# A change to a kernel

A Trainium2 kernel in Tile. Each change is traced through the code before it is run; then its result is given, and at the end why.

## The inputs

From the reference program:

~~~python
D_MODEL = 1024
BATCH = 1
SEQ = 256
DEPTH = 2
GRID_W = 64
CTX_LEN = 256
EPS = 1e-6
MIX_W = D_MODEL
S5_W = D_MODEL // 4
S5_GROUP = 16
S5_GROUPS = S5_W // S5_GROUP
S5_STATE = 64
MLA_V = 64
MLA_W = D_MODEL // 2
MLA_HEADS = MLA_W // MLA_V
MLA_NOPE = 64
MLA_ROPE = 32
MLA_Q_RANK = 384
MLA_KV_RANK = 256
MLA_SCALE = 1.0 / math.sqrt(MLA_NOPE + MLA_ROPE)
ROPE_BASE = 10000.0
Q_BLOCK = 128
HY_W = D_MODEL // 4
HY_ORDER = 2
HY_POS_EMB = 33
HY_FILTER_W = 64
HY_MIN_DECAY = math.log(1e-2) / 1.5
HY_MAX_DECAY = math.log(1e-2) / 0.3
P_IN = S5_W + MLA_Q_RANK + MLA_KV_RANK + MLA_ROPE + 3 * HY_W
MOE_GROUPS = 4
MOE_PER_GROUP = 8
MOE_EXPERTS = MOE_GROUPS * MOE_PER_GROUP
MOE_TOP_K = 2
MOE_HIDDEN = 512
MOE_BLOCK = 256
kernel_name = 'hybrid_s5_mla_hyena_hmoe_diffusion'
~~~

The reference program's inputs, by name, type and shape:

~~~text
x: float32 [1, 256, 1024]
c: float32 [1, 1024]
ctx: float32 [1, 256, 1024]
c_ctx: float32 [1024]
ada_w: float32 [2, 1024, 6144]
ada_b: float32 [2, 6144]
norm1_g: float32 [2, 1024]
norm2_g: float32 [2, 1024]
w_in: float32 [2, 1024, 1696]
s5_lambda_re: float32 [2, 2, 16, 64]
s5_lambda_im: float32 [2, 2, 16, 64]
s5_log_dt: float32 [2, 2, 16]
s5_b_re: float32 [2, 2, 16, 64, 16]
s5_b_im: float32 [2, 2, 16, 64, 16]
s5_c_re: float32 [2, 2, 16, 16, 64]
s5_c_im: float32 [2, 2, 16, 16, 64]
s5_d: float32 [2, 256]
s5_glu_w: float32 [2, 256, 256]
mla_q_norm_g: float32 [2, 384]
mla_kv_norm_g: float32 [2, 256]
mla_w_uq: float32 [2, 384, 768]
mla_w_ukv: float32 [2, 256, 1024]
hy_short_w: float32 [2, 3, 768]
hy_short_b: float32 [2, 768]
hy_f_w1: float32 [2, 33, 64]
hy_f_b1: float32 [2, 64]
hy_f_w2: float32 [2, 64, 64]
hy_f_b2: float32 [2, 64]
hy_f_w3: float32 [2, 64, 1024]
hy_f_b3: float32 [2, 1024]
hy_f_freq: float32 [2, 2, 64]
hy_bias: float32 [2, 2, 256]
mix_norm_g: float32 [2, 1024]
w_out: float32 [2, 1024, 1024]
moe_w_group: float32 [2, 1024, 4]
moe_w_expert: float32 [2, 1024, 32]
moe_w1: float32 [2, 32, 1024, 512]
moe_w3: float32 [2, 32, 1024, 512]
moe_w2: float32 [2, 32, 512, 1024]
final_g: float32 [1024]
~~~

## The kernel

This version passes the check below. Parts that the changes do not touch are left out, as marked.

~~~python
import math
from contextlib import ExitStack
import numpy as np
import concourse.bass as bass
import concourse.tile as tile
from concourse import mybir
F32 = mybir.dt.float32
F32R = mybir.dt.float32r
BF = mybir.dt.bfloat16
I32 = mybir.dt.int32
AF = mybir.ActivationFunctionType
OP = mybir.AluOpType
AX = mybir.AxisListType
D = 1024
NT = 512
NS = 256
KD = 8
# ... lines 18 to 20 left out
NE = 32
CAP = 64
MAGIC = 12582912.0
INV2PI = 1.0 / (2.0 * math.pi)
C1 = 6.28125
C2 = 2.0 * math.pi - 6.28125
# ... lines 27 to 32 stand in the diff
def seg(s):
    return slice(s * NS, (s + 1) * NS)
def weave(*gens):
    gens = [g if isinstance(g, tuple) else (g, 1) for g in gens]
    while gens:
        left = []
        for g, n in gens:
            for _ in range(n):
                if next(g, gens) is gens:
                    break
            else:
                left.append((g, n))
        gens = left
def build(tc, A, dbg=None):
# ... lines 47 to 50 left out
    pool = ctx.enter_context(tc.tile_pool(name="pages", bufs=NPAGE))
    PS = [None]
    cnt = [0]
    stage = ["z"]
    def uid(n):
        cnt[0] += 1
        return f"{stage[0]}{n}_{cnt[0]}"
    def cons(shape, dt=F32, tag=None):
        t = uid(tag or "c")
        return cpool.tile(shape, dt, name=t, tag=t)
    def bank(p=128, n=512, side=False):
        tag = "pd" if side == 2 else ("pa" if side and NBANK[1] else "ps")
        return PS[0].tile([p, n], F32, name=uid("b"), tag=tag, bufs=NBANK[("ps", "pa", "pd").index(tag)])
    def page(dt=F32):
        return pool.tile([128, 1024], dt, name=uid("pg"), tag="pg")
    def halves():
        rest = []
        def half(dt=F32):
            if not rest:
                p = page()
                rest.extend((p[:, 512:1024], p[:, 0:512]))
            t = rest.pop()
            return t if dt is F32 else t.bitcast(dt)
        return half
    def load(src, p=128, dt=F32):
        t = page(dt)
        n = 1
        for k in src.shape[1:]:
            n *= k
        d = t[:p, :n]
        nc.sync.dma_start(d if dt is F32 else d.bitcast(F32), src.rearrange("p a b -> p (a b)") if len(src.shape) == 3 else src)
        return t
    def act(out, in_, f, **kw):
        nc.scalar.activation(out, in_, f, **kw)
    def copy(j, out, in_):
        (nc.vector.tensor_copy if j % 2 else nc.scalar.copy)(out, in_)
# ... lines 87 to 91 left out
    ident = cons([128, 128], tag="ident")
    nc.sync.dma_start(ident, A["ident"])
    chps, mods, A1s, A2s = [], [], [], []
    for i in range(2):
        chps.append(cons([128, CP_W], tag="chp"))
        mods.append(cons([128, 48, 2], tag="mod"))
        A1s.append(cons([128, KD, 2], tag="A1"))
        A2s.append(cons([128, KD, 2], tag="A2"))
# ... lines 100 to 103 left out
    hpi = cons([128, 1], tag="hpi")
# ... lines 105 to 107 left out
    xT = cons([128, KD, NT], tag="xT")
# ... lines 109 to 114 left out
        half = halves()
# ... lines 116 to 139 left out
    def rstd_of(tiles, nch, n=NT, on_pe=False, side=False):
        half = halves()
        nt = n // 128
# ... lines 143 to 174 left out
    def sin_reduced(k, x):
        nc.vector.tensor_scalar(k, x, INV2PI, MAGIC, op0=OP.mult, op1=OP.add)
        nc.vector.tensor_scalar(k, k, MAGIC, None, op0=OP.subtract)
# ... lines 178 to 286 stand in the diff
                pr_, pi_ = (T[:, j].rearrange("p e g -> p g e")[:, gs, :, None].to_broadcast([128, 4, 8, 16]) for j in range(2))
                mr_, mi_ = (m[:, gs, None, :].to_broadcast([128, 4, 8, 16]) for m in M)
                def v4(t):
                    return t.rearrange("p (g e h) -> p g e h", g=4, h=16)
                x, y = half(), half()
                dr_, di_ = dst[0][g4], dst[1][g4]
                nc.vector.tensor_mul(v4(dr_), pr_, mr_)
                nc.gpsimd.tensor_mul(v4(x), pi_, mi_)
                nc.vector.tensor_sub(dr_, dr_, x)
                nc.gpsimd.tensor_mul(v4(y), pr_, mi_)
                nc.vector.tensor_mul(v4(di_), pi_, mr_)
                if neg:
                    nc.vector.scalar_tensor_tensor(di_, di_, -1.0, y, op0=OP.mult, op1=OP.subtract)
                else:
                    nc.vector.tensor_add(di_, di_, y)
                yield
        def s5_drive_matrices():
# ... lines 304 to 316 stand in the diff
                    copy(g4, vs, vt)
                    V["T"][ri][g4] = vs
                    yield
# ... lines 320 to 332 stand in the diff
            for n in range(5):
                square(E[:, n + 1], E[:, n])
                unit(E[:, n + 1])
            for _ in range(3):
                nc.vector.tensor_mul(mag, mag, mag)
            yield
            stage[0] = "S5r"
            T = [page(), page()]
# ... lines 341 to 347 left out
            for l in range(1, 6):
                n = 1 << l
                b_r, b_i = (E[:, l, j, :, None].to_broadcast([128, 16, n]) for j in range(2))
                a_r, a_i = Tv[0][:, :, 0:n], Tv[1][:, :, 0:n]
                o_r, o_i = Tv[0][:, :, n:2 * n], Tv[1][:, :, n:2 * n]
# ... lines 353 to 360 left out
            act(rv, mag[:, :, None].to_broadcast([128, 16, 64]), AF.Copy)
            nc.gpsimd.memset(rv[:, :, 0:1], 0.0)
            V["rot"] = T
            V["rho"] = rho
            yield
# ... lines 366 to 383 stand in the diff
            nc.vector.memset(hA[64:65, 256:512], 1.0)
            act(h2, h2, AF.Sin)
            yield
            sk, dk = [], []
            for t in range(2):
                stage[0] = "SPEC"
# ... lines 390 to 396 stand in the diff
                if t == 0:
                    nc.vector.memset(tw[0:1, :], 0.0)
                    nc.vector.tensor_add(tf[0:1, :], tf[0:1, :], hyb)
# ... lines 400 to 402 left out
                sk.append(s_)
                dk.append(tw)
                yield
            hk = halves()
# ... lines 407 to 432 stand in the diff
            p = page()
            t = V["ht"]()
            scaled(t, k, rstd1, A1, 0)
# ... lines 436 to 445 left out
        def ahead(n):
# ... lines 447 to 466 left out
        def s5_chunks(u):
            stage[0] = "S5b"
            half = halves()
            Ut = [half(), half()]
            for t4 in range(2):
                b = bank(side=True)
                for t in range(4):
                    for m in range(2):
                        nc.tensor.matmul(b[64 * m:64 * m + 64, t * 128:(t + 1) * 128], u[m][:, t4 * 4 + t:512:8], ident,
                                         start=True, stop=True, tile_position=(0, 64 * m))
                bv = b.rearrange("p (t g h) -> p g t h", t=4, g=8)
                for g4 in range(2):
                    copy(g4, Ut[g4].rearrange("p (g t h) -> p g t h", g=4, t=8)[:, :, t4 * 4:t4 * 4 + 4, :],
                         bv[:, g4 * 4:g4 * 4 + 4])
            yield
            stage[0] = "S5b"
            U = [half(), half()]
            for g4 in range(2):
                b = bank(side=True)
                for g in range(4):
                    nc.tensor.transpose(b[:, g * 128:(g + 1) * 128], Ut[g4][:, g * 128:(g + 1) * 128], ident)
                copy(g4, U[g4], b)
            V["U"] = U
            yield
# ... lines 491 to 493 left out
        def s5_scan():
            T, rho = V["rot"], V["rho"]
            Sc = V["Sc"] = [page(), page()]
            for g8 in range(2):
# ... lines 498 to 518 left out
                X = [x[:, 0:512], x[:, 512:1024]]
# ... lines 520 to 533 left out
                for ri, op in ((0, OP.subtract), (1, OP.add)):
                    dv = Sc[ri][:, gc].rearrange("p (g s c) -> p g s c", g=8, s=2)
                    gv = G[ri].rearrange("p (g s c) -> p g s c", g=8, s=2)
                    xv = X[ri].rearrange("p (g s c) -> p g s c", g=8, s=2)
# ... lines 538 to 596 stand in the diff
        def s5_readout():
            stage[0] = "S5d"
            half = halves()
            Sc, R = V["Sc"], V["R"]
# ... lines 601 to 643 left out
        def attention_inputs():
# ... lines 645 to 707 left out
        def q_norm():
            stage[0] = "QKV"
            V["cqn"] = normed(V["cq"], CP_QG, rstd_of(V["cq"], 384, nq))
            yield
# ... lines 712 to 778 left out
        def attention():
            kc, qc, vt = V["kc"], V["qc"], V["v"]
            ho = halves()
            for hp in range(4):
# ... lines 783 to 846 left out
                copy(hp, o, ob)
                ymla.append(o)
                yield
        def hyena():
# ... lines 851 to 857 stand in the diff
                for t in range(2):
                    b = bank(n=nq, side=True)
                    for s in range(nsg):
# ... lines 861 to 870 left out
            for o_ in range(2):
                Yr, Yi = [], []
                for r in range(2):
                    stage[0] = "HY"
                    half = halves()
                    X = []
# ... lines 877 to 885 left out
                    a, c_, b_, d_ = (half()[:, 0:nq] for _ in range(4))
# ... lines 887 to 915 left out
        def first_projections(rstd1):
# ... lines 917 to 928 left out
            for m in range(4):
                copy(m, (V["u"] + V["kv"])[m], b4[m])
        def chain(*gens):
            for g in gens:
# ... lines 933 to 952 stand in the diff
        def merged(tl, n, o_):
            stage[0] = "OUT"
            r = rstd_of(tl, n, nq)
# ... lines 956 to 970 left out
        stage[0] = "OUT"
# ... lines 972 to 990 left out
    def moe(i):
        mod, A2 = mods[i], A2s[i]
        s0 = i
        c0 = s0 * NS
        n = NT - c0
        nt = n // 128
        mctx = ExitStack()
        mo = mctx.enter_context(tc.tile_pool(name=f"mo{i}", bufs=1))
        pctx = ExitStack()
        PS[0] = pctx.enter_context(tc.tile_pool(name=f"pp{i}", bufs=1, space=bass.MemoryType.PSUM))
        stage[0] = "ROUT"
        half = halves()
        def keep(shape, dt=F32):
# ... lines 1004 to 1006 left out
        used = [0]
        def sc(*shape):
# ... lines 1009 to 1013 left out
            if len(shape) == 1:
                return t.rearrange("p (t a) -> p t a", t=nt)
            return t.rearrange("p (t a b) -> p t a b", t=nt, a=shape[0])
        rw = page()[:, 0:KD * 36].rearrange("p (k e) -> p k e", k=KD)
# ... lines 1018 to 1024 stand in the diff
            t = half()[:, 0:n]
            scaled(t, k, rstd, A2, s0)
            for s in range(s0, 2):
                c = slice(s * NS - c0, (s + 1) * NS - c0)
# ... lines 1029 to 1110 left out
        nc.vector.tensor_copy(items, nb[0:1, 1, NE - 1:NE])
        aux = keep([128, nt, NE, 4], F32R)
        nc.vector.memset(aux[:, :, :, 3].bitcast(F32), 0.0)
# ... lines 1114 to 1120 stand in the diff
            return mo.tile(shape, dt, name=uid(tag), tag=tag, bufs=bufs)
        def pb(tag, bufs=1, p=128, k=512):
            return px.tile([p, k], F32, name=uid(tag), tag=tag, bufs=bufs)
# ... lines 1124 to 1131 stand in the diff
            act(h_, b[:, 0:256], AF.Silu)
            nc.vector.tensor_mul(h_, h_, b[:, 256:512])
        def turn(h_, hT):
            b = pb("pT")
            for j in range(2):
                nc.tensor.transpose(b[:, j * 128:(j + 1) * 128], h_[:, j * 128:(j + 1) * 128], ident)
            nc.vector.tensor_copy(hT, b[:, 0:256].rearrange("p (a b) -> p a b", a=2))
# ... lines 1139 to 1147 stand in the diff
            for t in range(nt):
                nc.tensor.matmul(b[:, 0:ax.shape[2] * 4], G[t], ax[:, t].rearrange("p e c -> p (e c)"),
                                 start=(t == 0), stop=(t == nt - 1))
            return b
# ... lines 1152 to 1156 left out
        stage[0] = "MOE"
        G_, X_, info_, Y_, GT_ = {}, {}, {}, {}, {}
        def choose(q):
            G_[q] = page(F32R)[:, 0:nt * 4 * CAP].rearrange("p (t e c) -> p t e c", t=nt, e=4)
            nc.vector.tensor_tensor(G_[q], iotaN[:, None, None, 0:CAP].to_broadcast([128, nt, 4, CAP]),
                                    pos[:, :, 4 * q:4 * q + 4, None].to_broadcast([128, nt, 4, CAP]), op=OP.is_equal)
            xp = [page().rearrange("p (e k c) -> p e k c", e=2, k=KD) for _ in range(2)]
# ... lines 1164 to 1170 stand in the diff
                    for j, hs in enumerate((hH, hL)):
                        nc.tensor.matmul(b[:, kk * 256:(kk + 1) * 256], hs[t][:, k * 128:(k + 1) * 128],
                                         G[:, t].rearrange("p e c -> p (e c)"),
                                         start=(t == 0 and j == 0), stop=(t == nt - 1 and j == 1))
            bv = b.rearrange("p (k e c) -> p k e c", k=2, e=4)
            for e in range(4):
# ... lines 1177 to 1183 stand in the diff
            wt = wk([128, 4], "wt", 4)
            for j in range(2):
                own, oth = slice(64 * j, 64 * j + 64), slice(64 - 64 * j, 128 - 64 * j)
# ... lines 1187 to 1190 left out
        def combine(p, ks):
            for k in ks:
                b = pb("pC", 2)[:, 0:n]
# ... lines 1194 to 1199 stand in the diff
                gather(0, k2)
            info(0, 0)
# ... lines 1202 to 1211 stand in the diff
                    gather(q + 1, r4)
                    if r4 == 3:
                        info(q + 1, 0)
                        info(q + 1, 1)
                hT = wk([128, 2, 128], "hT", 1)
# ... lines 1217 to 1223 stand in the diff
                for h in range(2):
                    rows = slice(64 * h, 64 * h + 64)
                    yh = Y_[p][0][64 * r:64 * r + 64, h * 512:(h + 1) * 512]
                    act(yh, b[rows], AF.Copy, scale=wt[rows, r:r + 1])
                    nc.vector.scalar_tensor_tensor(Y_[p][1][64 * r:64 * r + 64, h * 512:(h + 1) * 512], b[rows],
                                                   wt[rows, r:r + 1], yh.bitcast(F32), op0=OP.mult, op1=OP.subtract)
                if p:
                    combine(p - 1, range(4 * r + 2, 4 * r + 4))
# ... lines 1232 to 1238 stand in the diff
        with tc.For_i(0, nc.values_load(items, min_val=0, max_val=2 * NT // CAP), 1):
            nc.vector.tensor_scalar(item, item, 1.0, None, op0=OP.add)
            hv = page()
            le = hv[:, 0:NE]
# ... lines 1243 to 1248 left out
            w13 = [load(A["w13"][i][bass.ds(ev, 1), k].rearrange("a p b -> (a p) b")) for k in range(KD)]
            w2 = [load(A["w2"][i][bass.ds(ev, 1), k].rearrange("a p b -> (a p) b")) for k in range(4)]
# ... lines 1251 to 1265 left out
            ax = wk([128, nt, 4], "ax", 1, F32R)
            af = wk([128, nt, 4], "af", 1)
            nc.vector.tensor_reduce(af[:, :, :, None], av, axis=AX.X, op=OP.add)
            nc.vector.tensor_copy(ax, af)
# ... lines 1270 to 1285 stand in the diff
            nc.vector.tensor_add(inf1[:, 1:2], inf1[:, 2:3], bi1[:, 2:3])
            gt = page().rearrange("p (h c) -> p h c", h=2)
            nc.vector.memset(gt, 0.0)
# ... lines 1289 to 1299 stand in the diff
                bo = pb("pC", 2)[:, 0:n]
                nc.tensor.matmul(bo, yg[:, (k % 4) * 128:(k % 4 + 1) * 128], gt[:, k // 4, 0:n], start=True, stop=True)
                residual(bo, k)
        mctx.close()
# ... lines 1304 to 1321 left out
    stage[0] = "FIN"
    with tc.tile_pool(name="fin", bufs=1) as fin, tc.tile_pool(name="fp", bufs=1, space=bass.MemoryType.PSUM) as PS[0]:
# ... lines 1324 to 1331 left out
def prep(inputs):
# ... lines 1333 to 1369 left out
    ldt = np.broadcast_to(f["s5_log_dt"][..., None], (2, 2, 16, 64))
# ... lines 1371 to 1392 left out
    ang = 2 * np.pi * ((n * fr) % 512) / 512
    Fm = np.concatenate([np.cos(ang), -np.sin(ang)], 1)
# ... lines 1395 to 1398 left out
    IF = np.concatenate([wgt * np.cos(ang.T), -wgt * np.sin(ang.T)], 0)
    IF[256] = (-1.0) ** z(256) / 512
    o["IF"] = c(IF.reshape(4, 128, 256).transpose(1, 0, 2).astype(np.float32))
    rows = np.repeat(z(4), 64).astype(np.float32)
# ... lines 1403 to 1417 left out
_KSCR = (2, 16, 4, 960)
# ... lines 1419 to 1422 left out
    arrays, A = {}, {}
    for name, a in prep(inputs).items():
        arrays["in_" + name] = a
        A[name] = nc.dram_tensor("in_" + name, a.shape, F32, kind="ExternalInput").ap()
    A["out"] = nc.dram_tensor("out_0", (128, KD, NS), F32, kind="ExternalOutput").ap()
    A["kscr"] = nc.dram_tensor("kscr", _KSCR, F32, kind="Internal").ap()
# ... lines 1429 to 1433 left out
~~~

## The check

Each version is built for the chip and then run in the instruction-level simulator with its race detector on. The run must end, and the outputs must be finite and agree with the reference within bounds. A version can fail by a data race, a semaphore race, a deadlock, NaN or inf, wrong values, a read of memory that it has not written, or a refusal by the build. The simulator fills memory that was never written with NaN and refuses most reads of bytes that still belong to an earlier tile. Tile gives a tile its slot at its first write; tiles of one tag take their slots in the order in which the code first writes them, while other ready work may be reordered; a deadlock over slots is found when the kernel is built.

## Change 1, to the kernel above

~~~diff
--- before.py
+++ after.py
@@ -27,6 +27,7 @@
 PI_CLIP = 3.1415925
 BIG = 1.0e30
 NPAGE = 44
+NFIRST, NSTEP, NLAST = 30, 1, 8
 NBANK = (4, 2, 2)
 CP_ADAB, CP_N1, CP_N2, CP_QG, CP_KVG, CP_MIX, CP_SW, CP_SB, CP_D = 0, 48, 56, 64, 67, 69, 77, 95, 101
 CP_W = 105
@@ -178,109 +179,128 @@
         nc.vector.scalar_tensor_tensor(x, k, -C1, x, op0=OP.mult, op1=OP.add)
         nc.vector.scalar_tensor_tensor(x, k, -C2, x, op0=OP.mult, op1=OP.add)
         nc.vector.tensor_scalar(x, x, PI_CLIP, -PI_CLIP, op0=OP.min, op1=OP.max)
-    W_ = {}
-    def loads(i, e, what=(0, 1)):
-        if e < NE:
-            for j in what:
-                W_[i, e, j] = [load(A["w2" if j else "w13"][i, e, k]) for k in range(4 if j else KD)]
-    def mixer(i):
-        chp, mod, A1 = chps[i], mods[i], A1s[i]
-        s0 = i
-        cq0 = s0 * NS
-        nq = NT - cq0
-        nsg = 2 - s0
-        mctx = ExitStack()
-        PS[0] = mctx.enter_context(tc.tile_pool(name=f"ps{i}", bufs=1, space=bass.MemoryType.PSUM))
-        mx = mctx.enter_context(tc.tile_pool(name=f"mx{i}", bufs=1))
+    class Stream:
+        def __init__(self, i):
+            self.src = [A["w13"][i, e, k] if k < KD else A["w2"][i, e, k - KD] for e in range(NE) for k in range(KD + 4)]
+            self.pages, self.used, self.limit = [], 0, 0
+        def pump(self, limit=None):
+            self.limit = self.limit if limit is None else limit
+            while len(self.pages) < min(len(self.src), self.used + self.limit):
+                self.pages.append(load(self.src[len(self.pages)]))
+        def next(self):
+            if self.used:
+                self.pages[self.used - 1] = None
+            self.pump()
+            self.used += 1
+            return self.pages[self.used - 1]
+    def layer_weights(i):
         V = {}
+        chp = chps[i]
+        cut = []
         def small(shape):
-            t = uid("s")
-            return mx.tile(shape, F32, name=t, tag=t)
-        lam = small([128, 3, 16])
-        nc.sync.dma_start(lam, A["s5lam"][i])
-        sp = load(A["s5bc"][i])
-        br, bi, cr, ci = (sp[:, j * 256:(j + 1) * 256].rearrange("p (g h) -> p g h", h=16) for j in range(4))
-        fzd = page()
-        fz, dec = fzd[:, 0:512], fzd[:, 512:1024]
-        nc.sync.dma_start(fz[0:33, 0:256], A["zT"])
-        nc.sync.dma_start(fz[0:33, 256:320], A["fw1"][i])
-        nc.sync.dma_start(fz[0:64, 320:388], A["fw2"][i])
-        nc.sync.dma_start(dec, A["decay"].rearrange("p a b -> p (a b)"))
-        fw3 = load(A["fw3"][i], 65)
-        hyb = small([1, 512])
-        nc.sync.dma_start(hyb, A["hyb"][i])
-        Fm = load(A["F"])
-        if i == 0:
-            for k4 in range(2):
-                nc.sync.dma_start(xT[:, k4 * 4:k4 * 4 + 4], A["xT"][:, k4 * 4:k4 * 4 + 4])
-        stage[0] = "S5a"
-        lre, lim, ldt = lam[:, 0], lam[:, 1], lam[:, 2]
-        z = small([128, 6, 16])
-        dt, ang, mag, kz = z[:, 0], z[:, 1], z[:, 2], z[:, 5]
-        cs, sn = z[:, 3], z[:, 4]
-        act(dt, ldt, AF.Exp)
-        nc.vector.tensor_mul(mag, lre, dt)
-        nc.vector.tensor_mul(ang, lim, dt)
-        act(mag, mag, AF.Exp)
-        sin_reduced(kz, ang)
-        nc.vector.scalar_tensor_tensor(cs, ang, -1.0, ang, op0=OP.mult, op1=OP.max)
-        act(sn, ang, AF.Sin)
-        act(cs, cs, AF.Sin, scale=-1.0, bias=hpi)
-        usq = small([128, 3, 16])
+            n = 1
+            for d_ in shape[1:]:
+                n *= d_
+            if not cut or cut[1] + n > 1024:
+                cut[:] = [page(), 0]
+            t = cut[0][:shape[0], cut[1]:cut[1] + n]
+            cut[1] += n
+            if len(shape) == 2:
+                return t
+            names = "abc"[:len(shape) - 1]
+            return t.rearrange("p (%s) -> p %s" % (" ".join(names), " ".join(names)), **dict(zip(names, shape[1:])))
+        X = {}
+        def start(sbank):
+            stage[0] = "S5a"
+            lam = small([128, 3, 16])
+            nc.sync.dma_start(lam, A["s5lam"][i])
+            sp = load(A["s5bc"][i])
+            br, bi, cr, ci = (sp[:, j * 256:(j + 1) * 256].rearrange("p (g h) -> p g h", h=16) for j in range(4))
+            fzd = page()
+            fz, dec = fzd[:, 0:512], fzd[:, 512:1024]
+            nc.sync.dma_start(fz[0:33, 0:256], A["zT"])
+            nc.sync.dma_start(fz[0:33, 256:320], A["fw1"][i])
+            nc.sync.dma_start(fz[0:64, 320:388], A["fw2"][i])
+            nc.sync.dma_start(dec, A["decay"].rearrange("p a b -> p (a b)"))
+            fw3 = load(A["fw3"][i], 65)
+            hyd = page()
+            hyb = hyd[0:1, 0:512]
+            nc.sync.dma_start(hyb, A["hyb"][i])
+            eye = hyd[:, 512:528]
+            nc.sync.dma_start(eye, A["eye16"])
+            Fm = load(A["F"])
+            X.update(sbank=sbank, lam=lam, br=br, bi=bi, cr=cr, ci=ci, fz=fz, dec=dec, fw3=fw3, hyb=hyb, eye=eye, Fm=Fm)
         def unit(e):
-            nc.vector.tensor_mul(usq[:, 0:2], e, e)
-            nc.vector.tensor_add(usq[:, 2], usq[:, 0], usq[:, 1])
-            nc.vector.tensor_scalar(usq[:, 2], usq[:, 2], -0.5, 1.5, op0=OP.mult, op1=OP.add)
-            nc.vector.tensor_mul(e, e, usq[:, 2:3].to_broadcast([128, 2, 16]))
-        unit(z[:, 3:5])
-        P = small([128, 2, 9, 16])
-        nc.vector.memset(P[:, 0, 0], 1.0)
-        nc.vector.memset(P[:, 1, 0], 0.0)
-        nc.vector.tensor_mul(P[:, 0, 1], mag, cs)
-        nc.vector.tensor_mul(P[:, 1, 1], mag, sn)
-        q = small([128, 6, 16])
-        nc.vector.tensor_mul(q[:, 0], lre, lre)
-        nc.vector.tensor_mul(q[:, 1], lim, lim)
-        nc.vector.tensor_add(q[:, 0], q[:, 0], q[:, 1])
-        nc.vector.reciprocal(q[:, 0], q[:, 0])
-        nc.vector.tensor_scalar(q[:, 1], P[:, 0, 1], -1.0, None, op0=OP.add)
-        nc.vector.tensor_mul(q[:, 2], q[:, 1], lre)
-        nc.vector.tensor_mul(q[:, 3], P[:, 1, 1], lim)
-        nc.vector.tensor_add(q[:, 2], q[:, 2], q[:, 3])
-        nc.vector.tensor_mul(q[:, 2], q[:, 2], q[:, 0])
-        nc.vector.tensor_mul(q[:, 4], P[:, 1, 1], lre)
-        nc.vector.tensor_mul(q[:, 5], q[:, 1], lim)
-        nc.vector.tensor_sub(q[:, 4], q[:, 4], q[:, 5])
-        nc.vector.tensor_mul(q[:, 4], q[:, 4], q[:, 0])
-        qr = q[:, 2, :, None].to_broadcast([128, 16, 16])
-        qi = q[:, 4, :, None].to_broadcast([128, 16, 16])
-        Bt = page()
-        B = Bt[:, 0:512].rearrange("p (r g h) -> p r g h", r=2, g=16)
-        t1 = Bt[:, 512:768].rearrange("p (g h) -> p g h", h=16)
-        nc.vector.tensor_mul(B[:, 0], br, qr)
-        nc.vector.tensor_mul(t1, bi, qi)
-        nc.vector.tensor_sub(B[:, 0], B[:, 0], t1)
-        nc.vector.tensor_mul(B[:, 1], bi, qr)
-        nc.vector.tensor_mul(t1, br, qi)
-        nc.vector.tensor_add(B[:, 1], B[:, 1], t1)
-        tp = small([128, 2, 4, 16])
-        for n, m in ((1, 1), (2, 2), (4, 4)):
-            a_r, a_i = P[:, 0, 1:1 + m], P[:, 1, 1:1 + m]
-            b_r = P[:, 0, n:n + 1].to_broadcast([128, m, 16])
-            b_i = P[:, 1, n:n + 1].to_broadcast([128, m, 16])
-            o_r, o_i = P[:, 0, n + 1:n + 1 + m], P[:, 1, n + 1:n + 1 + m]
-            nc.vector.tensor_mul(o_r, a_r, b_r)
-            nc.vector.tensor_mul(tp[:, 0, :m], a_i, b_i)
-            nc.vector.tensor_sub(o_r, o_r, tp[:, 0, :m])
-            nc.vector.tensor_mul(o_i, a_r, b_i)
-            nc.vector.tensor_mul(tp[:, 1, :m], a_i, b_r)
-            nc.vector.tensor_add(o_i, o_i, tp[:, 1, :m])
-        PR = small([128, 2, 8, 16])
-        nc.vector.tensor_copy(PR[0:64], P[0:64, :, 1:9])
-        nc.vector.tensor_copy(PR[64:128], P[64:128, :, 8:0:-1])
-        PV = small([128, 2, 8, 16])
-        nc.vector.tensor_copy(PV[0:64], P[0:64, :, 7::-1])
-        nc.vector.tensor_copy(PV[64:128], P[64:128, :, 0:8])
+            nc.vector.tensor_mul(X["usq"][:, 0:2], e, e)
+            nc.vector.tensor_add(X["usq"][:, 2], X["usq"][:, 0], X["usq"][:, 1])
+            nc.vector.tensor_scalar(X["usq"][:, 2], X["usq"][:, 2], -0.5, 1.5, op0=OP.mult, op1=OP.add)
+            nc.vector.tensor_mul(e, e, X["usq"][:, 2:3].to_broadcast([128, 2, 16]))
+        def powers():
+            stage[0] = "S5a"
+            lam, br, bi = X["lam"], X["br"], X["bi"]
+            lre, lim, ldt = lam[:, 0], lam[:, 1], lam[:, 2]
+            z = small([128, 6, 16])
+            dt, ang, mag, kz = z[:, 0], z[:, 1], z[:, 2], z[:, 5]
+            cs, sn = z[:, 3], z[:, 4]
+            act(dt, ldt, AF.Exp)
+            nc.vector.tensor_mul(mag, lre, dt)
+            nc.vector.tensor_mul(ang, lim, dt)
+            act(mag, mag, AF.Exp)
+            sin_reduced(kz, ang)
+            nc.vector.scalar_tensor_tensor(cs, ang, -1.0, ang, op0=OP.mult, op1=OP.max)
+            act(sn, ang, AF.Sin)
+            act(cs, cs, AF.Sin, scale=-1.0, bias=hpi)
+            X["usq"] = small([128, 3, 16])
+            unit(z[:, 3:5])
+            P = small([128, 2, 9, 16])
+            nc.vector.memset(P[:, 0, 0], 1.0)
+            nc.vector.memset(P[:, 1, 0], 0.0)
+            nc.vector.tensor_mul(P[:, 0, 1], mag, cs)
+            nc.vector.tensor_mul(P[:, 1, 1], mag, sn)
+            q = small([128, 6, 16])
+            nc.vector.tensor_mul(q[:, 0], lre, lre)
+            nc.vector.tensor_mul(q[:, 1], lim, lim)
+            nc.vector.tensor_add(q[:, 0], q[:, 0], q[:, 1])
+            nc.vector.reciprocal(q[:, 0], q[:, 0])
+            nc.vector.tensor_scalar(q[:, 1], P[:, 0, 1], -1.0, None, op0=OP.add)
+            nc.vector.tensor_mul(q[:, 2], q[:, 1], lre)
+            nc.vector.tensor_mul(q[:, 3], P[:, 1, 1], lim)
+            nc.vector.tensor_add(q[:, 2], q[:, 2], q[:, 3])
+            nc.vector.tensor_mul(q[:, 2], q[:, 2], q[:, 0])
+            nc.vector.tensor_mul(q[:, 4], P[:, 1, 1], lre)
+            nc.vector.tensor_mul(q[:, 5], q[:, 1], lim)
+            nc.vector.tensor_sub(q[:, 4], q[:, 4], q[:, 5])
+            nc.vector.tensor_mul(q[:, 4], q[:, 4], q[:, 0])
+            qr = q[:, 2, :, None].to_broadcast([128, 16, 16])
+            qi = q[:, 4, :, None].to_broadcast([128, 16, 16])
+            Bt = page()
+            B = Bt[:, 0:512].rearrange("p (r g h) -> p r g h", r=2, g=16)
+            t1 = Bt[:, 512:768].rearrange("p (g h) -> p g h", h=16)
+            nc.vector.tensor_mul(B[:, 0], br, qr)
+            nc.vector.tensor_mul(t1, bi, qi)
+            nc.vector.tensor_sub(B[:, 0], B[:, 0], t1)
+            nc.vector.tensor_mul(B[:, 1], bi, qr)
+            nc.vector.tensor_mul(t1, br, qi)
+            nc.vector.tensor_add(B[:, 1], B[:, 1], t1)
+            tp = small([128, 2, 4, 16])
+            for n, m in ((1, 1), (2, 2), (4, 4)):
+                a_r, a_i = P[:, 0, 1:1 + m], P[:, 1, 1:1 + m]
+                b_r = P[:, 0, n:n + 1].to_broadcast([128, m, 16])
+                b_i = P[:, 1, n:n + 1].to_broadcast([128, m, 16])
+                o_r, o_i = P[:, 0, n + 1:n + 1 + m], P[:, 1, n + 1:n + 1 + m]
+                nc.vector.tensor_mul(o_r, a_r, b_r)
+                nc.vector.tensor_mul(tp[:, 0, :m], a_i, b_i)
+                nc.vector.tensor_sub(o_r, o_r, tp[:, 0, :m])
+                nc.vector.tensor_mul(o_i, a_r, b_i)
+                nc.vector.tensor_mul(tp[:, 1, :m], a_i, b_r)
+                nc.vector.tensor_add(o_i, o_i, tp[:, 1, :m])
+            PR = small([128, 2, 8, 16])
+            nc.vector.tensor_copy(PR[0:64], P[0:64, :, 1:9])
+            nc.vector.tensor_copy(PR[64:128], P[64:128, :, 8:0:-1])
+            PV = small([128, 2, 8, 16])
+            nc.vector.tensor_copy(PV[0:64], P[0:64, :, 7::-1])
+            nc.vector.tensor_copy(PV[64:128], P[64:128, :, 0:8])
+            X.update(z=z, mag=mag, B=B, PR=PR, PV=PV)
         def expand(T, M, dst, neg, half):
             for g4 in range(4):
                 gs = slice(g4 * 4, g4 * 4 + 4)
@@ -304,13 +324,13 @@
             stage[0] = "S5a"
             half, hv = halves(), halves()
             M = [[half() for _ in range(4)] for _ in range(2)]
-            yield from expand(PV, (B[:, 0], B[:, 1]), M, False, hv)
+            yield from expand(X["PV"], (X["B"][:, 0], X["B"][:, 1]), M, False, hv)
             V["T"] = [[None] * 4 for _ in range(2)]
             ht = halves()
             for ri in range(2):
                 for g4 in range(4):
                     stage[0] = "S5b"
-                    vt = bank(side=True)
+                    vt = X["sbank"]()
                     for g in range(4):
                         nc.tensor.transpose(vt[:, g * 128:(g + 1) * 128], M[ri][g4][:, g * 128:(g + 1) * 128], ident)
                     vs = ht()
@@ -320,13 +340,14 @@
         def s5_rotation():
             stage[0] = "S5r"
             E = small([128, 6, 2, 16])
+            mag = X["mag"]
             def square(d, a):
-                nc.vector.tensor_mul(usq[:, 0:2], a, a)
+                nc.vector.tensor_mul(X["usq"][:, 0:2], a, a)
                 nc.vector.scalar_tensor_tensor(d[:, 1], a[:, 0], 2.0, a[:, 1], op0=OP.mult, op1=OP.mult)
-                nc.vector.tensor_sub(d[:, 0], usq[:, 0], usq[:, 1])
+                nc.vector.tensor_sub(d[:, 0], X["usq"][:, 0], X["usq"][:, 1])
             e2 = small([128, 2, 16])
             e4 = small([128, 2, 16])
-            square(e2, z[:, 3:5])
+            square(e2, X["z"][:, 3:5])
             square(e4, e2)
             square(E[:, 0], e4)
             unit(E[:, 0])
@@ -366,18 +387,19 @@
         def spectrum():
             stage[0] = "SPEC"
             half = halves()
+            fz, dec, fw3, hyb, Fm = (X[n] for n in ("fz", "dec", "fw3", "hyb", "Fm"))
             w2b, b1, b2, f1, f2 = (fz[0:64, 320:384], fz[0:64, 384:385], fz[0:64, 385:386], fz[0:64, 386:387],
                                    fz[0:64, 387:388])
             hA, rk = half(), half()
             h1, h2 = hA[0:64, 0:256], hA[0:64, 256:512]
-            hp = bank(64, 256, side=True)
+            hp = X["sbank"]()[0:64, 0:256]
             nc.tensor.matmul(hp, fz[0:33, 256:320], fz[0:33, 0:256], start=True, stop=True)
             nc.vector.tensor_scalar(h1, hp, b1, f1, op0=OP.add, op1=OP.mult)
             sin_reduced(rk[0:64, 0:256], h1)
             act(h1, h1, AF.Sin)
             yield
             stage[0] = "SPEC"
-            hp = bank(64, 256, side=True)
+            hp = X["sbank"]()[0:64, 0:256]
             nc.tensor.matmul(hp, w2b, h1, start=True, stop=True)
             nc.vector.tensor_scalar(h2, hp, b2, f2, op0=OP.add, op1=OP.mult)
             sin_reduced(rk[0:64, 256:512], h2)
@@ -390,7 +412,7 @@
                 tf, tw = half(), half()
                 ddb = dec[:, None, t * 256:(t + 1) * 256].to_broadcast([128, 2, 256])
                 for dr, o_ in enumerate((tf, tw)):
-                    fb = bank(side=True)
+                    fb = X["sbank"]()
                     nc.tensor.matmul(fb, hA[0:65, 256 + t * 128:256 + (t + 1) * 128], fw3[0:65, dr * 512:(dr + 1) * 512],
                                      start=True, stop=True)
                     nc.vector.tensor_mul(o_.rearrange("p (a b) -> p a b", a=2), fb.rearrange("p (a b) -> p a b", a=2), ddb)
@@ -407,26 +429,99 @@
             Kre, Kim, KreB = [hk(), hk()], [hk(), hk()], hk()
             for r in range(2):
                 stage[0] = "SPEC"
-                b = bank(side=True)
+                b = X["sbank"]()
                 for t in range(2):
                     nc.tensor.matmul(b, Fm[:, t * 512 + r * 128:t * 512 + (r + 1) * 128], sk[t], start=(t == 0), stop=(t == 1))
                 nc.vector.tensor_copy(Kre[r], b)
                 if r == 0:
                     nc.scalar.copy(KreB, b)
-                b = bank(side=True)
+                b = X["sbank"]()
                 for t in range(2):
                     nc.tensor.matmul(b, Fm[:, t * 512 + 256 + r * 128:t * 512 + 256 + (r + 1) * 128], dk[t],
                                      start=(t == 0), stop=(t == 1))
                 act(Kim[r], b, AF.Copy)
                 yield
             stage[0] = "SPEC"
-            b = bank(side=True)
+            b = X["sbank"]()
             for t in range(2):
                 nc.tensor.matmul(b[0:1, :], Fm[:, t * 512 + 256:t * 512 + 257], sk[t], start=(t == 0), stop=(t == 1))
             nc.vector.memset(Kim[0][0:1, :], 0.0)
             nc.vector.tensor_copy(KreB[0:1, :], b[0:1, :])
             V["K"] = (Kre, Kim, KreB)
             yield
+        def s5_readout_matrices():
+            stage[0] = "S5a"
+            half, hv = halves(), halves()
+            R = V["R"] = [[half() for _ in range(4)] for _ in range(2)]
+            yield from expand(X["PR"], (X["cr"], X["ci"]), R, True, hv)
+            stage[0] = "S5c"
+            half = halves()
+            R0 = half().rearrange("p (r g h) -> p r g h", r=2, g=16)
+            nc.vector.tensor_copy(R0[:, 0], X["cr"])
+            nc.vector.tensor_scalar(R0[:, 1], X["ci"], -1.0, None, op0=OP.mult)
+            KT = page()
+            BM = [[half(), half()], [half(), half()]]
+            for d in range(2):
+                for ri in range(2):
+                    nc.gpsimd.memset(BM[d][ri], 0.0)
+                    hp_ = slice(64 * d, 64 * d + 64)
+                    nc.vector.tensor_copy(BM[d][ri][hp_].rearrange("p (g h) -> p g h", g=16)[:, :, 0:16], X["B"][hp_, ri])
+            eye = X["eye"]
+            dg = small([128, 4, 16])
+            nc.vector.tensor_mul(dg, eye[:, None, :].to_broadcast([128, 4, 16]),
+                                 chp[:, CP_D:CP_D + 4, None].to_broadcast([128, 4, 16]))
+            yield
+            for x in range(2):
+                kk = KT[:, x * 480:(x + 1) * 480].rearrange("p (g d h) -> p g d h", g=2, h=16)
+                for d in range(2):
+                    stage[0] = "S5c"
+                    b = X["sbank"]()
+                    for g in range(8 * x, 8 * x + 8):
+                        qd, g4 = g % 4, g // 4
+                        rows = slice(32 * qd, 32 * qd + 32)
+                        o = (g4 % 2) * 144
+                        for w, sl in ((R0, slice(o, o + 16)), (None, slice(o + 16, o + 144))):
+                            for ri in range(2):
+                                rhs = w[:, ri, g] if w is not None else R[ri][g // 4][:, (g % 4) * 128:(g % 4) * 128 + 128]
+                                nc.tensor.matmul(b[rows, sl], BM[d][ri][:, g * 32:g * 32 + 32], rhs,
+                                                 start=(ri == 0), stop=(ri == 1), tile_position=(0, 32 * qd))
+                    f = b[:, 0:288].rearrange("p (g e h) -> p g e h", g=2, h=16)
+                    if d == 0:
+                        act(kk[:, :, 8:15], f[:, :, 1:8], AF.Copy)
+                        nc.vector.tensor_add(kk[:, :, 7], f[:, :, 0], dg[:, 2 * x:2 * x + 2])
+                    else:
+                        act(kk[:, :, 0:7], f[:, :, 2:9], AF.Copy)
+                        nc.vector.tensor_add(kk[:, :, 7], kk[:, :, 7], f[:, :, 0])
+                    yield
+            stage[0] = "S5c"
+            for qd in range(4):
+                nc.gpsimd.dma_start(A["kscr"][i][:, qd, :], KT[32 * qd:32 * qd + 16, 0:960])
+            W = V["W"] = [page(), page()]
+            for tau in range(8):
+                for x in range(2):
+                    nc.gpsimd.dma_start(W[x][tau * 16:tau * 16 + 16, :].rearrange("p (g d) -> p g d", g=8),
+                                        A["kscr"][i].rearrange("h q (g d) -> h (q g) d", g=4)[
+                                            :, 8 * x:8 * x + 8, (7 - tau) * 16:(7 - tau) * 16 + 128])
+            yield
+        V.update(start=start, powers=powers, drive=s5_drive_matrices, rotation=s5_rotation, spectrum=spectrum,
+                 readout=s5_readout_matrices)
+        return V
+    V_ = [layer_weights(i) for i in range(2)]
+    def mixer(i):
+        chp, mod, A1 = chps[i], mods[i], A1s[i]
+        s0 = i
+        cq0 = s0 * NS
+        nq = NT - cq0
+        nsg = 2 - s0
+        mctx = ExitStack()
+        PS[0] = mctx.enter_context(tc.tile_pool(name=f"ps{i}", bufs=1, space=bass.MemoryType.PSUM))
+        mx = mctx.enter_context(tc.tile_pool(name=f"mx{i}", bufs=1))
+        V = V_[i]
+        if i == 0:
+            V["start"](lambda: bank(side=True))
+            for k4 in range(2):
+                nc.sync.dma_start(xT[:, k4 * 4:k4 * 4 + 4], A["xT"][:, k4 * 4:k4 * 4 + 4])
+            V["powers"]()
         hH, hL = [], []
         def inputs(k, rstd1):
             stage[0] = "INP"
@@ -538,59 +633,6 @@
                     nc.vector.tensor_tensor(dv[0:64, :, s0:], gv[0:64, :, s0:], xv[0:64, :, s0:], op=op)
                     nc.gpsimd.tensor_tensor(dv[64:128, :, s0:], gv[64:128, :, s0:, ::-1], xv[64:128, :, s0:, ::-1], op=op)
                 yield
-        def s5_readout_matrices():
-            stage[0] = "S5a"
-            half, hv = halves(), halves()
-            R = V["R"] = [[half() for _ in range(4)] for _ in range(2)]
-            yield from expand(PR, (cr, ci), R, True, hv)
-            stage[0] = "S5c"
-            half = halves()
-            R0 = half().rearrange("p (r g h) -> p r g h", r=2, g=16)
-            nc.vector.tensor_copy(R0[:, 0], cr)
-            nc.vector.tensor_scalar(R0[:, 1], ci, -1.0, None, op0=OP.mult)
-            KT = page()
-            BM = [[half(), half()], [half(), half()]]
-            for d in range(2):
-                for ri in range(2):
-                    nc.gpsimd.memset(BM[d][ri], 0.0)
-                    hp_ = slice(64 * d, 64 * d + 64)
-                    nc.vector.tensor_copy(BM[d][ri][hp_].rearrange("p (g h) -> p g h", g=16)[:, :, 0:16], B[hp_, ri])
-            eye = small([128, 16])
-            nc.sync.dma_start(eye, A["eye16"])
-            dg = small([128, 4, 16])
-            nc.vector.tensor_mul(dg, eye[:, None, :].to_broadcast([128, 4, 16]),
-                                 chp[:, CP_D:CP_D + 4, None].to_broadcast([128, 4, 16]))
-            yield
-            for x in range(2):
-                stage[0] = "S5c"
-                kps = [bank(side=True), bank(side=True)]
-                for g in range(8 * x, 8 * x + 8):
-                    qd, g4 = g % 4, g // 4
-                    rows = slice(32 * qd, 32 * qd + 32)
-                    for d in range(2):
-                        o = (g4 % 2) * 144
-                        for w, sl in ((R0, slice(o, o + 16)), (None, slice(o + 16, o + 144))):
-                            for ri in range(2):
-                                rhs = w[:, ri, g] if w is not None else R[ri][g // 4][:, (g % 4) * 128:(g % 4) * 128 + 128]
-                                nc.tensor.matmul(kps[d][rows, sl], BM[d][ri][:, g * 32:g * 32 + 32], rhs,
-                                                 start=(ri == 0), stop=(ri == 1), tile_position=(0, 32 * qd))
-                f, bb = (kps[j][:, 0:288].rearrange("p (g e h) -> p g e h", g=2, h=16) for j in range(2))
-                kk = KT[:, x * 480:(x + 1) * 480].rearrange("p (g d h) -> p g d h", g=2, h=16)
-                act(kk[:, :, 0:7], bb[:, :, 2:9], AF.Copy)
-                act(kk[:, :, 8:15], f[:, :, 1:8], AF.Copy)
-                nc.vector.tensor_add(kk[:, :, 7], f[:, :, 0], dg[:, 2 * x:2 * x + 2])
-                nc.vector.tensor_add(kk[:, :, 7], kk[:, :, 7], bb[:, :, 0])
-                yield
-            stage[0] = "S5c"
-            for qd in range(4):
-                nc.sync.dma_start(A["kscr"][i][:, qd, :], KT[32 * qd:32 * qd + 16, 0:960])
-            W = V["W"] = [page(), page()]
-            for tau in range(8):
-                for x in range(2):
-                    nc.sync.dma_start(W[x][tau * 16:tau * 16 + 16, :].rearrange("p (g d) -> p g d", g=8),
-                                        A["kscr"][i].rearrange("h q (g d) -> h (q g) d", g=4)[
-                                            :, 8 * x:8 * x + 8, (7 - tau) * 16:(7 - tau) * 16 + 128])
-            yield
         def Wg(g):
             j = (g % 4) * 4 + g // 4
             return V["W"][j // 8][:, (j % 8) * 128:(j % 8 + 1) * 128]
@@ -851,7 +893,7 @@
             hz = V["hz"]
             Kre, Kim, KreB = V["K"]
             stage[0] = "HY"
-            IF = load(A["IF"])
+            Fm, IF = load(A["F"]), load(A["IF"])
             hx = halves()
             def tokmajor(src):
                 out = []
@@ -933,20 +975,19 @@
                 yield from g
         if i == 0:
             rstd1 = rstd_of([xT[:, k, :] for k in range(KD)], D, on_pe=True)
-            weave(s5_drive_matrices())
+            weave(V["drive"]())
             weave(ada_part(0, 1))
             weave(ada_part(0, 0))
             first_projections(rstd1)
             ahead(1)
-            weave(s5_rotation(), s5_chunks(V["u"]), chain(attention_inputs(), spectrum()))
+            weave(V["rotation"](), s5_chunks(V["u"]), chain(attention_inputs(), V["spectrum"]()))
         else:
             rstd1 = rstd_of([xT[:, k, :] for k in range(KD)], D, on_pe=True)
             first_projections(rstd1)
             ahead(1)
-            weave(s5_drive_matrices(), s5_chunks(V["u"]), attention_inputs())
-            weave(s5_rotation(), spectrum())
+            weave(V["rotation"](), s5_chunks(V["u"]), attention_inputs())
         weave(s5_scan(), chain(kv_norm(), hyena_inputs()))
-        weave(s5_readout_matrices(), chain(q_norm(), keys_values()))
+        weave(*([V["readout"]()] if i == 0 else []), chain(q_norm(), keys_values()))
         weave(queries())
         parts = [(i, 2), (i, 3), (i, 4)] + ([(0, 5), (1, 1), (1, 0)] if i == 0 else [(1, 5)])
         Y = []
@@ -1018,7 +1059,8 @@
         nc.sync.dma_start(rw, A["router"][i])
         hH = [page(F32R) for _ in range(nt)]
         hL = [page(F32R) for _ in range(nt)]
-        loads(i, 0)
+        ws = Stream(i)
+        ws.pump(12)
         rstd = rstd_of([xT[:, k, c0:] for k in range(KD)], D, n)
         lg = bank(36, n)
         for k in range(KD):
@@ -1114,7 +1156,7 @@
         nc.vector.tensor_copy(aux[:, :, :, 0], tokid[:, 0:nt, None].to_broadcast([128, nt, NE]))
         nc.vector.tensor_copy(aux[:, :, :, 1], gatef)
         nc.vector.tensor_sub(aux[:, :, :, 2], gatef, aux[:, :, :, 1].bitcast(F32))
-        loads(i, 1)
+        ws.pump(NPAGE - 2 * nt - (nt * 4 * CAP + 1023) // 1024 - 9)
         pctx.close()
         px = mctx.enter_context(tc.tile_pool(name=f"px{i}", bufs=1, space=bass.MemoryType.PSUM, reuse_waits="tile"))
         def wk(shape, tag, bufs, dt=F32):
@@ -1124,8 +1166,9 @@
         def first_half(X, w13):
             b = pb("p13", 2)
             for k in range(KD):
+                w = next(w13)
                 for h in range(2):
-                    nc.tensor.matmul(b[64 * h:64 * h + 64, :], X[:, k, :], w13[k][:, h * 512:(h + 1) * 512],
+                    nc.tensor.matmul(b[64 * h:64 * h + 64, :], X[:, k, :], w[:, h * 512:(h + 1) * 512],
                                      start=(k == 0), stop=(k == KD - 1), tile_position=(0, 64 * h))
             return b
         def swiglu(b, h_):
@@ -1139,9 +1182,10 @@
         def second_half(hT, w2):
             b = pb("pY")
             for k in range(4):
+                w = next(w2)
                 for h in range(2):
                     nc.tensor.matmul(b[64 * h:64 * h + 64, :], hT[:, k % 2, (k // 2) * 64:(k // 2) * 64 + 64],
-                                     w2[k][:, h * 512:(h + 1) * 512], start=(k == 0), stop=(k == 3),
+                                     w[:, h * 512:(h + 1) * 512], start=(k == 0), stop=(k == 3),
                                      tile_position=(0, 64 * h))
             return b
         def slot_info(b, G, ax):
@@ -1164,7 +1208,7 @@
             X_[q] = [xp[e // 2][:, e % 2] for e in range(4)]
         def gather(q, k2):
             G, X4 = G_[q], X_[q]
-            b = pb("pG", 2)
+            b = pb("pG", 2 - (i == 0))
             for kk in range(2):
                 k = k2 * 2 + kk
                 for t in range(nt):
@@ -1177,7 +1221,7 @@
                 (nc.vector.tensor_copy if e % 2 else nc.scalar.copy)(X4[e][:, k2 * 2:k2 * 2 + 2, :], bv[:, :, e])
         def info(q, pr_):
             p = 2 * q + pr_
-            b = slot_info(pb("pG", 2), [G_[q][:, t, 2 * pr_:2 * pr_ + 2, :].rearrange("p e c -> p (e c)") for t in range(nt)],
+            b = slot_info(pb("pG", 2 - (i == 0)), [G_[q][:, t, 2 * pr_:2 * pr_ + 2, :].rearrange("p e c -> p (e c)") for t in range(nt)],
                           aux[:, :, 2 * p:2 * p + 2, :])
             idx = wk([128, 1], "idx", 4)
             nc.vector.tensor_copy(idx, b[:, 0:1])
@@ -1194,6 +1238,18 @@
                 for j in range(2):
                     nc.tensor.matmul(b, Y_[p][j][:, k * 128:(k + 1) * 128], GT_[p], start=(j == 0), stop=(j == 1))
                 residual(b, k)
+        def next_weights():
+            V = V_[1]
+            V["start"](lambda: pb("pX"))
+            yield
+            V["powers"]()
+            yield
+            for name in ("spectrum", "readout", "drive"):
+                for _ in V[name]():
+                    stage[0] = "MOE"
+                    yield
+        ahead = next_weights() if i == 0 else iter(())
+        pages = iter(ws.next, None)
         with tc.manual_schedule():
             choose(0)
             for k2 in range(4):
@@ -1202,10 +1258,11 @@
             info(0, 1)
             for e in range(NE):
                 q, r4, p, r = e // 4, e % 4, e // 2, e % 2
+                if i == 0:
+                    ws.pump(max(NLAST, min(ws.limit, NFIRST - NSTEP * e)))
                 if r4 == 0 and q + 1 < NQ:
                     choose(q + 1)
-                b = first_half(X_[q][r4], W_.pop((i, e, 0)))
-                loads(i, e + 2, (0,))
+                b = first_half(X_[q][r4], pages)
                 h_ = wk([128, 256], "h", 1)
                 swiglu(b, h_)
                 if q + 1 < NQ:
@@ -1217,7 +1274,10 @@
                 turn(h_, hT)
                 if p:
                     combine(p - 1, range(4 * r, 4 * r + 2))
-                b = second_half(hT, W_.pop((i, e, 1)))
+                if e >= 2:
+                    next(ahead, None)
+                stage[0] = "MOE"
+                b = second_half(hT, pages)
                 if r == 0:
                     Y_[p] = [page(F32R) for _ in range(2)]
                 idx, wt = info_[p]
@@ -1232,7 +1292,12 @@
                 if r == 1:
                     GT_[p] = wk([128, n], "GT", 2, F32R)
                     nc.vector.tensor_scalar(GT_[p], iotaN[:, 0:n], idx, None, op0=OP.is_equal)
-                loads(i, e + 2, (1,))
+                if e >= 2:
+                    next(ahead, None)
+                stage[0] = "MOE"
+            for _ in ahead:
+                pass
+            stage[0] = "MOE"
             combine(NE // 2 - 1, range(KD))
         item = keep([128, 1])
         nc.vector.memset(item, -1.0)
@@ -1270,16 +1335,20 @@
             G1 = page(F32R)[:, 0:nt * 2 * CAP].rearrange("p (t a c) -> p t a c", t=nt, a=2)
             nc.vector.tensor_tensor(G1, iotaN[:, None, None, 0:CAP].to_broadcast([128, nt, 2, CAP]),
                                     pm[:, :, :, None].to_broadcast([128, nt, 2, CAP]), op=OP.is_equal)
-            bx = pb("pC", 2)
-            for k in range(KD):
+            xt, xh = page(), page()
+            X = xh[:, 0:512].rearrange("p (k c) -> p k c", k=KD)
+            for c in range(2):
+                bx = pb("pC", 2)[0:CAP]
                 for t in range(nt):
                     for j, hs in enumerate((hH, hL)):
-                        nc.tensor.matmul(bx[:, k * CAP:(k + 1) * CAP], hs[t][:, k * 128:(k + 1) * 128],
-                                         G1[:, t, 0], start=(t == 0 and j == 0), stop=(t == nt - 1 and j == 1))
-            xh = page()
-            X = xh[:, 0:512].rearrange("p (k c) -> p k c", k=KD)
+                        nc.tensor.matmul(bx, G1[:, t, 0], hs[t][:, c * 512:(c + 1) * 512], start=(t == 0 and j == 0),
+                                         stop=(t == nt - 1 and j == 1))
+                copy(c, xt[0:CAP, c * 512:(c + 1) * 512], bx)
+            bx = pb("pG", 2 - (i == 0))
+            for k in range(KD):
+                nc.tensor.transpose(bx[:, k * CAP:(k + 1) * CAP], xt[0:CAP, k * 128:(k + 1) * 128], ident[0:CAP, 0:CAP])
             nc.vector.tensor_copy(X, bx.rearrange("p (k c) -> p k c", k=KD))
-            bi1 = slot_info(pb("pG", 2), [G1[:, t].rearrange("p a c -> p (a c)") for t in range(nt)], ax[:, :, None, :])
+            bi1 = slot_info(pb("pG", 2 - (i == 0)), [G1[:, t].rearrange("p a c -> p (a c)") for t in range(nt)], ax[:, :, None, :])
             inf1 = wk([128, 4], "inf1", 1)
             nc.vector.tensor_copy(inf1[:, 0:1], bi1[:, 0:1])
             nc.vector.tensor_copy(inf1[:, 2:3], bi1[:, 1:2])
@@ -1289,11 +1358,11 @@
             for h in range(2):
                 rows = slice(64 * h, 64 * h + 64)
                 nc.vector.tensor_scalar(gt[rows, h, 0:n], iotaN[rows, 0:n], inf1[rows, 0:1], None, op0=OP.is_equal)
-            b1 = first_half(X, w13)
+            b1 = first_half(X, iter(w13))
             swiglu(b1, xh[:, 512:768])
             hT1 = xh[:, 768:1024].rearrange("p (a b) -> p a b", a=2)
             turn(xh[:, 512:768], hT1)
-            by = second_half(hT1, w2)
+            by = second_half(hT1, iter(w2))
             yg = page()[:, 0:512]
             nc.vector.tensor_scalar(yg, by, inf1[:, 1:2], None, op0=OP.mult)
             for k in range(KD):
~~~

### Trace

1. The diff, in order.
 - New constants `NFIRST, NSTEP, NLAST = 30, 1, 8`.
 - `loads` gives way to `Stream`: a queue of 384 weight pages with lookahead `limit`, on the tag "pg" (`NPAGE = 44` slots).
 - `layer_weights(i)` takes the S5 and Hyena weight preparation out of `mixer`. `small` now cuts pages from tag "pg", and banks come from `X["sbank"]`.
 - The readout matrices use one bank per direction; their kscr DMAs move from sync to gpsimd.
 - `hyena` loads F again. `mixer(1)` drops drive, spectrum and readout.
 - `moe`: pumps, `next(w13)`, "pG" with `2 - (i == 0)` buffers, and `next_weights()` with two steps per expert from e = 2 inside `tc.manual_schedule()`.
 - The overflow loop gathers with G1 stationary, then transposes.

2. PSUM in `moe(0)`. The tags are p13 2, pT 1, pY 1, pC 2, pG 1, and the new pX 1: 8 banks of 2 KiB, which is all of them. In `moe(1)` pG is 2 and pX is never made: 8 again. Closed.

3. Readout with one bank. For d = 0 the code writes `kk[:, :, 8:15]` and index 7 (f plus dg). For d = 1 it writes 0:7 and adds `f[:, :, 0]` onto index 7. All 15 offsets are written before the DMA, and index 7 is written before it is added to. Closed.

4. kscr write, then read, both from gpsimd. The Trainium skill's DMA page says that one queue does not order two DMAs, so a completion wait is needed. These are tile instructions on one DRAM access pattern, and Tile emits semaphores from access history. Closed.

5. Overflow gather. `bx` is `[0:64]` by 512, and `xt[0:64, 0:1024]` is written by the two copies. Each transpose reads `xt[0:64, 128k:128k+128]` with a 64 by 64 identity and gives 128 partitions by 64 columns; eight of them fill 512 columns, one bank. Every byte read was written. Closed.

6. Names. `X["usq"]` is set in `powers` before `unit`; `z`, `mag`, `B`, `PR`, `PV` are set at its end; `eye` is `hyd[:, 512:528]`, loaded in `start`. Rotation in `mixer(1)` runs after all of that. Closed.

7. Page slots, weights. With i = 0, nt = 4, so the second pump has limit 44 - 8 - 1 - 9 = 26. Per expert, `ws.pump(max(NLAST, min(ws.limit, NFIRST - NSTEP * e)))` gives 26 at e = 0, 2 and 4, 25 at e = 5, 13 at e = 17, and 8 from e = 22. After a `next()` the queue has issued used - 1 + limit loads, so limit - 1 pages are loaded and not yet consumed.

8. Page slots, fixed part without the new generator: hH and hL 8, one live G, X of q and q+1 4, Y of p and p-1 4, so 17. 17 + 26 = 43, within 44. The 26 therefore leaves one page, and the question is where the generator's pages fit.

9. Pages of `next_weights`. `start`: the first `small` page (lam), sp, fzd, fw3, hyd, Fm: 6. `powers`: lam 48, z 96, usq 48, P 288, q 96, tp 128 and PR 256 words make 960; PV's 256 exceed 1024, so a second cut page, plus Bt: 8. Spectrum's first step writes hA and rk, one page: 9. All live on: sp feeds the readout, Bt the readout and drive, fzd, fw3, hyd, Fm and hA later spectrum steps, the cut pages the rotation.

10. First trips. At e = 2 `start` runs after the turn and `powers` at the end; at e = 3 spectrum steps 1 and 2. A page that lacks a slot can wait there, because work later in the code frees some: at e = 3, when hA is first written by VectorE, hT is already copied, so PE can run `second_half` (4 pages) and the last `combine` of Y_0 (2 pages). Count at hA: 25 weights + 8 + X_1 2 + Y_0 2 + Y_1 2 + 8 = 47, less 6 is 41, plus hA 42. This trip gets through.

11. Trip e = 4, `choose(2)`. Live: 26 weights + H 8 + X_1 2 + Y_1 2 + 9 = 47; G_2 makes 48. PE can still run `first_half` of e = 4, which needs only X_1 and loaded weights and frees 8. So G_2 gets a slot.

12. Trip e = 4, `gather(2, 0)`. The pages of X_2 get their slots at first write, which is the evacuation `(nc.vector.tensor_copy if e % 2 else nc.scalar.copy)(X4[e]...)`. The weight loads issued inside `first_half` precede it in the code: used = 56, issued = 55 + 26 = 81, so 25 unconsumed. Live: 25 + H 8 + G_2 1 + X_1 2 + Y_1 2 + generator 9 = 47 before X_2, 49 with it, against 44.

13. Can anything later free slots there? The 25 weights belong to `second_half(4)` and beyond. `second_half(4)` reads hT, whose copy in `turn` is `nc.vector.tensor_copy(hT, ...)`, behind the X_2 evacuations on VectorE. X_2 cannot be written before the earlier-coded weight loads have slots, and those loads lack three. H stays for all gathers; G_2 is needed by `gather(2, 1..3)`; X_1 through e = 7; Y_1 by `combine(1, ...)` through e = 5, whose later half follows `second_half(4)`. The generator's nine are needed by steps after this point. Hence the slots wait for X_2's evacuation and it waits for the slots.

14. Does reordering break the cycle? The region is under `tc.manual_schedule()`, so code order per engine is what the printed lines ask for. Were the hT copy moved ahead of the evacuation, four weights would be freed, yet X_2's two still need 45 slots and more generator steps follow. At e = 5 the pressure rises: limit 25 while spectrum adds its tf/tw pages and three K pages, and readout follows with R, BM and KT. The decline of one page per expert does not match that growth.

15. End state, for completeness: at limit 8 the held pages are 17 + 8 + about 15, under 44, and the overflow loop needs 19 + 8 + 15 = 42. Only the middle, from e = 4, overflows.

16. Weighing. Data hazards in steps 3 to 6 close. The page count at e = 4 exceeds the pool by several slots with consumers stuck behind the waiting write, so a slot deadlock found at build is the forecast. The remaining doubt is how freely the builder reorders inside the manual region.

Verdict before the run: it deadlocks (chance of passing: 27 in 100).

### Result

The version deadlocked.

~~~text
DeadlockException: Deadlock detected!
Tile MOEpg_729_3963 (needed by I-3964, InstDMACopy from kernel.py::82) is waiting for a slot of tag 'pg' of pool 'pages' (bufs=44); all of that tag's slots are held by MOEpg_616_3431, MOEpg_617_3432, MOEpg_664_3630, MOEpg_678_3690, MOEpg_679_3694, MOEpg_680_3698, MOEpg_681_3702, MOEpg_682_3706, MOEpg_683_3707, MOEpg_688_3785, MOEpg_690_3790, MOEpg_691_3794, MOEpg_692_3798, MOEpg_693_3802, MOEpg_694_3806, MOEpg_695_3810, MOEpg_696_3814, MOEpg_712_3896, MOEpg_713_3900, MOEpg_714_3904, MOEpg_715_3908, MOEpg_720_3938, MOEpg_721_3940, MOEpg_725_3947, MOEpg_726_3951, MOEpg_727_3955, MOEpg_728_3959,  [cut]
Tile SPECpX_740_4018 (needed by I-4019, InstMatmult from kernel.py::416) is waiting for a slot of tag 'pX' of pool 'px0' (bufs=1); all of that tag's slots are held by SPECpX_739_4015.
If the tiles on a line above must be live at the same time, raise bufs= for their tag or give some of them another tag.
  line 1498, in kernel: with tile.TileContext(nc, schedule_with_timeline_sim=True) as tc:
~~~

## Trying a fix

Steps 12 and 13 found this fault. `MOEpg_729` is the fifth of seven `first_half` loads at e = 4; the list is cut. `SPECpX_740` waits behind the same stall. A repair must lower the weight lookahead, since the generator's live pages cannot shrink; `NFIRST` sets it.

~~~diff
--- before.py
+++ after.py
@@ -28,5 +28,5 @@
 BIG = 1.0e30
 NPAGE = 44
-NFIRST, NSTEP, NLAST = 30, 1, 8
+NFIRST, NSTEP, NLAST = 18, 1, 8
 NBANK = (4, 2, 2)
 CP_ADAB, CP_N1, CP_N2, CP_QG, CP_KVG, CP_MIX, CP_SW, CP_SB, CP_D = 0, 48, 56, 64, 67, 69, 77, 95, 101
~~~

Limits become 18 at e = 0, 14 at e = 4, 10 at e = 8 and 8 from e = 10. At the end of e = 4 the count is 13 weights + 17 + 12 generator pages = 42. The end of e = 12 gives 7 + 17 + 17 = 41. Likely half-pages in left-out spectrum lines are included. The main risk is `mixer(1)`, which starts with about 15 prepared pages and has not been reached. Chance of passing: 70 in 100.

The patched version passed the check.

The run confirms that a lower limit removes the slot deadlock, and that `mixer(1)` follows without one; the patched version was not run on a chip. The patch cures the fault and gives up prefetch depth: 14 pages at e = 4 against 26. "must lower the weight lookahead" and "cannot shrink" are false: a start late enough for the limit to have fallen, in place of `if e >= 2:`, also keeps the generator's pages out of the trips that hold many weights. The half-pages in left-out spectrum lines were a guess.

## Why change 1 failed

The deciding rule is the check's own statement: tiles of one tag are first written in the order in which the code writes them, so X_2's evacuation cannot pass the weight loads coded before it.

One link is missing from the trace and the try. The first `fb` has its bank, but the `tensor_mul` that reads it writes a page that comes later in the tag and stands behind the evacuation on VectorE. The single pX slot therefore stays taken, and the second `fb` matmul blocks TensorE ahead of `second_half(4)`.

Before the change there was no generator to hold a page or a pX bank inside these trips, and the fixed part left room for the weights.

On a chip. The build stops while the instructions are being ordered, so no program exists and nothing reaches a chip.

The trace in hindsight. The forecast was right. Steps 11 to 13 decided it: 47 before X_2, and "those loads lack three".

Step 14, "four weights would be freed": false. Moving the hT copy frees none, because `second_half(4)` also stands behind I-4019 on TensorE, which step 13 omits. Step 14 at e = 5, "spectrum adds its tf/tw pages": false. `start` and `powers` run at e = 2, the two hidden layers at e = 3, and both tf/tw steps at e = 4, so only the K pages belong to e = 5.

Step 15, "Only the middle, from e = 4, overflows", was not run with the failing limits. The result settles the doubt about reordering: the manual region did not escape.

To carry over. When a change interleaves a second page consumer with a prefetch queue in one pool, count live pages at each first write in code order, and check which engine's next instruction would free one, including single-buffer PSUM tags that stand before it.
